# A change to a kernel

A Trainium2 kernel in Tile. Each change is traced through the code before it is run; then its result is given, and at the end why.

## The inputs

From the reference program:

~~~python
D_MODEL = 2048
BATCH = 1
SEQ = 256
DEPTH = 2
DEC_BATCH = 1
DEC_SEQ = 32
PAST_LEN = 512
CHUNK = 64
Q_BLOCK = 128
N_ATT_LAYERS = (DEPTH + 1) // 2
N_SSM_LAYERS = DEPTH // 2
H_FOX = 8
DH_FOX = D_MODEL // 16
W_FOX = H_FOX * DH_FOX
H_DIFF = 8
DK_DIFF = D_MODEL // 32
DV_DIFF = 2 * DK_DIFF
W_DIFF = H_DIFF * DV_DIFF
D_SSM = D_MODEL
GROUP_CH = 16
N_GROUPS = D_SSM // GROUP_CH
P_STATE = 64
EPS = 1e-6
NEG_INF = -1e30
FORGET_BIAS_INIT = 5.0
ALIBI_MAX_EXP = 8.0
ATT_SECTIONS = (W_FOX, W_FOX, W_FOX, H_FOX, W_FOX, H_DIFF * 2 * DK_DIFF, H_DIFF * 2 * DK_DIFF, W_DIFF, W_DIFF)
ATT_IN_COLS = 4 * W_FOX + H_FOX + 2 * H_DIFF * 2 * DK_DIFF + 2 * W_DIFF
kernel_name = 'hybrid_fox_diff_s5_stream_step'
_first_inputs = setup_inputs
_narrow_inputs = setup_inputs
~~~

The reference program's inputs, by name, type and shape:

~~~text
x_prompt: float32 [1, 256, 2048]
x_sample: float32 [1, 32, 2048]
cache_fox_k: float32 [1, 1, 512, 8, 128]
cache_fox_v: float32 [1, 1, 512, 8, 128]
cache_fox_logf: float32 [1, 1, 512, 8]
cache_diff_k: float32 [1, 1, 512, 8, 128]
cache_diff_v: float32 [1, 1, 512, 8, 128]
state_ssm_re: float32 [1, 1, 128, 64]
state_ssm_im: float32 [1, 1, 128, 64]
c_prompt: float32 [1, 2048]
c_sample: float32 [1, 2048]
norm_g: float32 [2, 2048]
w_mod: float32 [2, 2048, 6144]
b_mod: float32 [2, 6144]
w_in_att: float32 [1, 2048, 8200]
b_forget: float32 [1, 8]
w_out_att: float32 [1, 2048, 2048]
diff_lq1: float32 [1, 64]
diff_lk1: float32 [1, 64]
diff_lq2: float32 [1, 64]
diff_lk2: float32 [1, 64]
diff_subln_g: float32 [1, 128]
w_in_ssm: float32 [1, 2048, 4096]
ssm_a_re: float32 [1, 128, 64]
ssm_a_im: float32 [1, 128, 64]
ssm_b_re: float32 [1, 128, 64, 16]
ssm_b_im: float32 [1, 128, 64, 16]
ssm_c_re: float32 [1, 128, 16, 64]
ssm_c_im: float32 [1, 128, 16, 64]
ssm_d: float32 [1, 2048]
ssm_log_dt: float32 [1, 128]
w_glu: float32 [1, 2048, 2048]
b_glu: float32 [1, 2048]
w_out_ssm: float32 [1, 2048, 2048]
final_norm_g: float32 [2048]
~~~

## The kernel

This version passes the check below. Parts that the changes do not touch are left out, as marked.

~~~python
from contextlib import ExitStack
import numpy as np
import concourse.bass as bass
import concourse.tile as tile
from concourse import mybir
F32 = mybir.dt.float32
F32R = mybir.dt.float32r
AF = mybir.ActivationFunctionType
ALU = mybir.AluOpType
AXX = mybir.AxisListType.X
PSUM = bass.MemoryType.PSUM
DRAM = bass.MemoryType.DRAM
D = 2048
KT = D // 128
TP = 256
TS = 32
T = TP + TS
PAST = 512
H = 8
LC = 8
NJ = T // LC
JP = TP // LC
EPS = 1e-6
NEG = 1e30
MAGIC = 12582912.0
GELU_C = 0.7978845608028654
N_IN = 8200
COL = dict(qf=0, kf=1024, vf=2048, f=3072, zf=3080, qd=4104, kd=5128, vd=6152, zd=7176)
NST = 4
NHL = 2
class Plan:
    LINK = 0.1
    def __init__(self):
        self.at = dict(pe=0.0, act=0.0, dve=0.0, pool=0.0, sp=0.0, dma=0.0)
        self.written = {}
        self.read = {}
        self.base = {}
        self.last = 0.0
    @staticmethod
    def span(ap):
        dims = list(ap.ap)
        lo = ap.offset % dims[0][0] if dims[0][0] else ap.offset
        hi = lo
        for st, n in dims[1:]:
            if st < 0:
                lo += st * (n - 1)
            else:
                hi += st * (n - 1)
        return ap.tensor.name, lo, hi
    def note(self, book, ap, t):
        name, lo, hi = self.span(ap)
        L = book.setdefault(name, [])
        L.append((lo, hi, t))
        if len(L) > 64:
            del L[:32]
    def when(self, book, ap):
        name, lo, hi = self.span(ap)
        return max([t for a, b, t in book.get(name, ()) if a <= hi and lo <= b], default=0.0)
    def run(self, eng, cost, outs, ins, tail=0.0):
        t = self.at[eng]
        for a in ins:
            t = max(t, self.when(self.written, a) + self.LINK)
        for a in outs:
            t = max(t, self.base.get(a.tensor.name, 0.0), self.when(self.written, a), self.when(self.read, a))
        self.at[eng] = t + cost
        end = t + cost + tail
        for a in ins:
            self.note(self.read, a, end)
        for a in outs:
            self.note(self.written, a, end)
        self.last = max(self.last, end)
        return end
    def done(self, name):
        return max([x[2] for x in self.read.get(name, ())] + [x[2] for x in self.written.get(name, ())] + [0.0])
class Engine:
    def __init__(self, eng, name, plan):
        self.eng, self.name, self.plan = eng, name, plan
    def __getattr__(self, fn):
        f = getattr(self.eng, fn)
        def call(*a, **k):
            aps = [x for x in a if hasattr(x, "tensor")]
            out = k.get("out", aps[0] if aps else None)
            ins = [x for x in a if hasattr(x, "tensor") and x is not out]
            outs = [out]
            for n, x in k.items():
                if n == "accum_out" and x is not None:
                    outs.append(x)
                elif n != "out" and hasattr(x, "tensor"):
                    ins.append(x)
            self.cost(fn, out, ins, outs, k)
            return f(*a, **k)
        return call
    def cost(self, fn, out, ins, outs, k):
        p = self.plan
        n = 1
        for d in out.shape[1:]:
            n *= d
        if fn == "dma_start":
            t = max([p.when(p.written, a) for a in ins] + [p.at[self.name], p.base.get(out.tensor.name, 0.0)])
            p.at[self.name] = t + (0.45 if self.name != "pool" else 1.0)
            size = n * out.shape[0] * 4 / 360e3
            p.at["dma"] = max(p.at["dma"], t + 0.6) + size
            end = p.at["dma"] + 2.0
            p.note(p.written, out, end)
            for a in ins:
                p.note(p.read, a, end)
            p.last = max(p.last, end)
            return
        if self.name == "pe":
            r = ins[1] if len(ins) > 1 else ins[0]
            w = 1
            for d in r.shape[1:]:
                w *= d
            c = w * 0.00042 * (1 if r.dtype == F32R else 4) if fn == "matmul" else 0.107
            if fn == "matmul" and r.dtype != F32R and out.shape[0] <= 32:
                c /= 4
            c += 0.003
        elif self.name == "act":
            c = n * 0.000833 + 0.1 + (0.1 if len(outs) > 1 else 0)
        elif self.name == "dve":
            c = 0.07 + n * (0.00055 if fn in ("tensor_scalar", "tensor_copy", "memset") else 0.00105)
# ... lines 122 to 124 left out
class Pool:
    def __init__(self, pool, bufs, plan):
        self.pool, self.bufs, self.plan, self.ring = pool, bufs, plan, {}
    def tile(self, shape, dtype, name, tag=None):
        t = self.pool.tile(shape, dtype, tag=tag, name=name) if tag else self.pool.tile(shape, dtype, name=name)
        r = self.ring.setdefault(tag or name, [])
        if len(r) >= self.bufs:
            self.plan.base[t.tensor.name] = self.plan.done(r.pop(0))
        r.append(t.tensor.name)
        return t
class Keys(dict):
    def __init__(self, plan):
        self.plan = plan
    def add(self, key):
        self[key] = self.plan.last
class Tasks:
    MARGIN = 0.3
    BACKLOG = 4.0
    def __init__(self, plan):
        self.tasks = []
        self.plan = plan
        self.forced = False
    def add(self, gen, front=False, at=0.0):
        t = [gen, at]
        if front:
            self.tasks.insert(0, t)
        else:
            self.tasks.append(t)
        return t
    def step(self, n, force=False):
        p = self.plan
        done = 0
        for t in list(self.tasks):
            if done >= n:
                break
            if not force and p.at["pe"] < t[1]:
                continue
            if not force and max(p.at["act"], p.at["dve"]) > p.at["pe"] + self.BACKLOG:
                break
            p.last = 0.0
            try:
                r = next(t[0])
            except StopIteration:
                self.tasks.remove(t)
                done += 1
                continue
            if p.last or r != "w":
                t[1] = p.last + self.MARGIN - (r if isinstance(r, float) else 0.0)
                done += 1
        return done
    def until(self, cond, n=4):
        idle = 0
        while not cond():
            if self.step(n):
                idle = 0
                continue
            self.forced = True
            moved = self.step(1, force=True)
            self.forced = False
            idle = 0 if moved else idle + 1
            assert idle < 50, "side work waits for the main stream"
def build(tc, I, O):
    nc = tc.nc
    plan = Plan()
    pe, act, dve, pool, sp = (Engine(e, n, plan) for e, n in (
        (nc.tensor, "pe"), (nc.scalar, "act"), (nc.vector, "dve"), (nc.gpsimd, "pool"), (nc.sync, "sp")))
    def tpool(stack, name, bufs, **kw):
        return Pool(stack.enter_context(tc.tile_pool(name=name, bufs=bufs, **kw)), bufs, plan)
    with ExitStack() as ctx:
        const = tpool(ctx, "const", 1)
        wst = tpool(ctx, "wst", NST)
        whl = tpool(ctx, "whl", NHL)
        actp = tpool(ctx, "actp", 4)
        mxp = tpool(ctx, "mxp", 1)
# ... lines 199 to 202 left out
        earlyp = tpool(early, "earlyp", 1, side="right")
        side = Tasks(plan)
        ready = Keys(plan)
        banks = {"s0": 0.0, "s1": 0.0, "s2": 0.0}
        def mm(out, lhsT, rhs, start=True, stop=True):
            pe.matmul(out, lhsT=lhsT, rhs=rhs, start=start, stop=stop, skip_group_check=True)
        def TT(o, a, b, op, eng=dve):
            eng.tensor_tensor(o, a, b, op=op)
        def tsc(o, a, s1, s2=None, op0=ALU.mult, op1=ALU.add, eng=dve):
            if s2 is None:
                eng.tensor_scalar(out=o, in0=a, scalar1=s1, scalar2=None, op0=op0)
            else:
                eng.tensor_scalar(out=o, in0=a, scalar1=s1, scalar2=s2, op0=op0, op1=op1)
        bank_of = {}
        def take(shape, name):
            b = min(banks, key=banks.get)
            del banks[b]
            t = pside.tile(shape, F32, tag=b, name=name)
            bank_of[id(t)] = (b, t)
            return t
        def give(*ts):
            for t in ts:
                banks[bank_of.pop(id(t))[0]] = plan.done(t.tensor.name)
        def room(n=1):
            while sum(side.forced or t <= plan.at["pe"] for t in banks.values()) < n or len(banks) < n:
                yield "w"
        def wait(*keys):
            while not all(k in ready and (side.forced or ready[k] <= plan.at["pe"]) for k in keys):
                yield "w"
        def need(*keys):
            side.until(lambda: all(k in ready for k in keys))
        def cload(name, shape, p=const, eng=pool):
            t = p.tile(list(shape), F32, name="c_" + name)
            eng.dma_start(t, I[name])
            return t
# ... lines 238 to 242 left out
        ones = const.tile([128, 128], F32, name="ones")
        dve.memset(ones, 1.0)
        mhalf = const.tile([128, 1], F32, name="mhalf")
        dve.memset(mhalf, -0.5)
        modT = const.tile([128, 2, 48, 2], F32, name="modT")
        gate = const.tile([128, 2, KT, 2], F32, name="gate")
        scl = const.tile([128, 2, KT, 2], F32, name="scl")
        cs = earlyp.tile([128, KT, 32], F32, name="cs")
        dve.memset(cs, 0.0)
        th0 = earlyp.tile([128, KT, 2], F32, name="th0")
        act.activation(th0, cT, AF.Tanh, scale=0.5)
        tsc(th0, th0, 0.5, 0.5)
        TT(cs[:, :, 0:2], cT, th0, ALU.mult)
        nrm = const.tile([128, 3], F32, name="nrm")
        diag = const.tile([128, T], F32, name="diag")
        def rms_bcast(parts):
            ps = take([128, 512], "rms_ps")
            for i, t0 in enumerate((0, 128, T - 128)):
                for j, s in enumerate(parts):
                    mm(ps[:, i:i + 1], s[:, t0:t0 + 128], ones[:, 0:1], start=j == 0, stop=j == len(parts) - 1)
            tsc(nrm, ps[:, 0:3], 1.0 / D, EPS)
            pool.tensor_tensor(nrm, nrm, mhalf[:, 0:1].to_broadcast([128, 3]), op=ALU.pow)
            for i, (t0, c0, n) in enumerate(((0, 0, 128), (128, 0, 128), (256, 96, 32))):
                tsc(diag[:, t0:t0 + n], ident[:, c0:c0 + n], nrm[:, i:i + 1])
            give(ps)
            out = take([128, T], "rstd_ps")
            mm(out, ones, diag)
            return out
        jobs = []
        st_of, hl_of = {}, {}
        pos = dict(load=0, run=0)
        swap = {}
        def pump():
            while pos["load"] < len(jobs):
                k = swap.get(pos["load"], pos["load"])
                j = jobs[k]
                if j["kind"] == "fn":
                    j["fn"]()
                else:
                    if len(st_of) >= NST:
                        break
                    t = wst.tile([128, 4, 512], F32, tag="w", name="w")
                    sp.dma_start(t, j["src"])
                    st_of[k] = t
                pos["load"] += 1
        def split_one(k):
            st = st_of.pop(k)
            hi = whl.tile([128, 4, 512], F32R, tag="hi", name="hi")
            lo = whl.tile([128, 4, 512], F32R, tag="lo", name="lo")
            act.copy(hi, st)
            TT(lo, st, hi.bitcast(F32), ALU.subtract)
            hl_of[k] = (hi, lo)
        mod_gen = [None]
        def run_jobs(upto, n_side):
            while pos["run"] < upto:
                t = pos["run"]
                j = jobs[t]
                pump()
                ahead, k = 0, t
                while k < len(jobs) and ahead < NHL:
                    if jobs[k]["kind"] == "main":
                        if k not in hl_of and k in st_of:
                            split_one(k)
                            pump()
                        ahead += 1
                    k += 1
                if j.get("before"):
                    j["before"]()
                if j["kind"] == "main":
                    hi, lo = hl_of.pop(t)
                    g, c = j["group"], j["chunk"]
                    xh, xl = act_t[j["stage"], c]
                    first, last = j["first"], j["last"]
                    for n in range(4):
                        if first:
                            g["ps"][n] = pm.tile([128, 512], F32, tag="m", name="m")
                        ps = g["ps"][n]
                        for k in range(4):
                            a = hi[:, k, n * 128:(n + 1) * 128]
                            b = lo[:, k, n * 128:(n + 1) * 128]
                            mm(ps[:, 0:T], a, xh[:, k, :], start=first and k == 0, stop=False)
                            mm(ps[:, 0:T], a, xl[:, k, :], start=False, stop=False)
                            mm(ps[:, 0:T], b, xh[:, k, :], start=False, stop=last and k == 3)
                        if last:
                            plan.last = 0.0
                            g["evac"](n, ps[:, 0:T], c)
                        side.step(n_side)
                elif j["kind"] == "mod":
                    st = st_of[t]
                    m = j["mod"]
                    if j["i"] == 0:
                        if mod_gen[0] is not None:
                            side.until(lambda: "sb_free" in mod_gen[0])
                        m["ps"] = pside.tile([128, 512], F32, tag="mod", name="mod_ps")
                    for q in range(4):
                        mm(m["ps"][32 * q:32 * q + 32, :], cs[:, 4 * j["i"] + q, :], st[:, q, :],
                           start=j["i"] == 0, stop=j["i"] == 3)
                    del st_of[t]
                    if j["i"] == 3:
                        prev, mod_gen[0] = mod_gen[0], m
                        side.add(mod_fin(m, prev), True)
                    side.step(n_side)
                plan.last = plan.at["pe"]
                if j.get("key"):
                    ready.add(j["key"])
                pos["run"] = t + 1
        def mod_fin(m, prev):
            l, s = m["l"], m["s"]
            if prev:
                yield from wait(("mod", prev["l"], prev["s"]))
            sb = earlyp.tile([128, 512], F32, tag="modsb", name="modsb")
            act.copy(sb, m["ps"])
            m["sb_free"] = True
            yield
            yield from room()
            o = take([128, 4, 2], "modT_ps")
            for q in range(4):
                mm(o[:, q, :], sb[:, q * 128:(q + 1) * 128], sel[:, 0:2])
            sl = modT[:, l, 4 * s:4 * s + 4, :]
            TT(sl, o, bmodT[:, l, 4 * s:4 * s + 4].unsqueeze(2).to_broadcast([128, 4, 2]), ALU.add)
            give(o)
            q0 = 4 * (s % 4)
            if s // 4 == 1:
                dve.scalar_tensor_tensor(scl[:, l, q0:q0 + 4, :], sl, 1.0,
                                         gT[:, l, q0:q0 + 4].unsqueeze(2).to_broadcast([128, 4, 2]),
                                         op0=ALU.add, op1=ALU.mult)
            elif s // 4 == 2:
                tsc(gate[:, l, q0:q0 + 4, :], sl, 0.5 if l == 0 else 0.125)
            ready.add(("mod", l, s))
            yield
        def mod_jobs(l, s):
            m = dict(l=l, s=s)
            return [dict(kind="mod", mod=m, i=i,
                         src=I["w_mod"][l, 512 * i:512 * i + 512, 512 * s:512 * s + 512].rearrange(
                             "(k p) n -> p k n", p=128)) for i in range(4)]
        def main_job(wname, col0, c, group, stage, first=None, last=None, **kw):
            return dict(kind="main", group=group, chunk=c, stage=stage,
                        src=I[wname][512 * c:512 * c + 512, col0:col0 + 512].rearrange("(k p) n -> p k n", p=128),
                        first=c == 0 if first is None else first, last=c == 3 if last is None else last, **kw)
        def new_group(evac):
            return dict(ps=[None] * 4, evac=evac)
        act_t = {}
        def act_chunk(stage, c):
            hi = actp.tile([128, 4, T], F32R, tag="ah", name="ah")
            lo = actp.tile([128, 4, T], F32R, tag="al", name="al")
            act_t[stage, c] = (hi, lo)
            return hi, lo
        def act_split(stage, prev, keys, src, after=None):
            for c in range(4):
                yield from wait(("free", prev, c), *keys(c))
                hi, lo = act_chunk(stage, c)
                s = src(c)
                for i in range(0, 4, 2):
                    act.copy(hi[:, i:i + 2, :], s[:, i:i + 2, :])
                    TT(lo[:, i:i + 2, :], s[:, i:i + 2, :], hi[:, i:i + 2, :].bitcast(F32), ALU.subtract)
                ready.add((stage, c))
                if after:
                    after(c)
                yield
        PARTS = (("p", 0, TP), ("s", TP, T))
        MX = mxp.tile([128, 20, T], F32, name="MX")
        def slot(k):
            return k if k < 12 else k + 4
# ... lines 406 to 410 left out
        ssq = s0.tile([128, T], F32, name="ssq")
        rstd0 = s0.tile([128, T], F32, name="rstd0")
        wf = s0.tile([128, KT, 32], F32, name="wf")
        fsum = pc.tile([128, T], F32, name="fsum")
        def x_load():
            for i in range(4):
                sp.dma_start(MX[:, 4 * i:4 * i + 4, :], I["xT"][:, 4 * i:4 * i + 4, :])
        def x_stats():
            for k in range(KT):
                sq = s0.tile([128, T], F32, tag=f"hf{k % 2}", name="sq")
# ... lines 421 to 428 left out
            ps = rms_bcast([ssq])
            act.copy(rstd0, ps)
            give(ps)
            ready.add("rstd0")
            yield
        def h0_chunk(c):
            yield from wait("rstd0", ("mod", 0, 4 + c), ("mod", 0, c))
            hi, lo = act_chunk("h0", c)
            hfs = []
            for i in range(4):
                k = 4 * c + i
                t = s0.tile([128, T], F32, tag=f"ht{k % 2}", name="ht")
                hf = s0.tile([128, T], F32, tag=f"hf{i}", name="hf")
                hfs.append(hf)
                TT(t, MX[:, k, :], rstd0, ALU.mult)
                for b, (_, a0, a1) in enumerate(PARTS):
                    tsc(hf[:, a0:a1], t[:, a0:a1], scl[:, 0, k, b:b + 1], modT[:, 0, k, b:b + 1])
                act.copy(hi[:, i, :], hf)
                TT(lo[:, i, :], hf, hi[:, i, :].bitcast(F32), ALU.subtract)
                if c:
                    yield
# ... lines 450 to 457 left out
            if c == 0:
                act.copy(fsum, fps)
            else:
                TT(fsum, fps, fsum, ALU.add)
# ... lines 462 to 465 left out
        NPT = 24
        par_d = dram.tile([128, 64, NPT], F32, name="par_d")
        w1_d = dram.tile([KT, 128, 2, 4, 128], F32, name="w1_d")
        bb_d = dram.tile([128, 64, 2, 16], F32, name="bb_d")
        def views(PT):
            return dict(apr=PT[:, :, 0:9], api=PT[:, :, 9:18], a8x=PT[:, :, 18:20], fr=PT[:, :, 20],
                        fi=PT[:, :, 21], nfi=PT[:, :, 22], a8r=PT[:, :, 8])
        def disc(V, spt):
            def tt(n):
                return spt.tile([128, 64], F32, name="d_" + n)
# ... lines 476 to 478 left out
            eb = spt.tile([128, 1], F32, name="d_eb")
# ... lines 480 to 489 left out
            tsc(n_, n_, MAGIC, op0=ALU.add)
            tsc(n_, n_, MAGIC, op0=ALU.subtract)
            c1 = 6.28125
            c2 = float(np.float32(np.floor((2 * np.pi - c1) * 2 ** 21) / 2 ** 21))
# ... lines 494 to 509 left out
            for k in range(2, 9):
                p, q = k // 2, k - k // 2
                TT(s1, apr[:, :, p], apr[:, :, q], ALU.mult)
                TT(s2, api[:, :, p], api[:, :, q], ALU.mult)
                TT(apr[:, :, k], s1, s2, ALU.subtract)
                TT(s1, apr[:, :, p], api[:, :, q], ALU.mult)
                TT(s2, api[:, :, p], apr[:, :, q], ALU.mult)
# ... lines 517 to 524 left out
            yield
            tsc(r, apr[:, :, 1], 1.0, op0=ALU.subtract)
            ni = api[:, :, 1]
            TT(dt, r, ar, ALU.mult)
# ... lines 529 to 532 left out
            TT(mg, r, ai, ALU.mult)
            TT(dt, dt, mg, ALU.subtract)
            TT(fi, dt, s1, ALU.mult)
            tsc(nfi, fi, -1.0)
            ready.add("disc")
            yield
        def bbar(V, i, raw, p):
            o = p.tile([128, 4, 2, 16], F32, tag="bb%d" % (i % 2), name="bb")
            t = p.tile([128, 4, 2, 16], F32, tag="bbt", name="bbt")
            def f(a):
                return a[:, 4 * i:4 * i + 4].unsqueeze(2)
            TT(o, raw, f(V["fr"]).unsqueeze(3).to_broadcast([128, 4, 2, 16]), ALU.mult, pool)
            TT(t[:, :, 0, :], raw[:, :, 1, :], f(V["nfi"]).to_broadcast([128, 4, 16]), ALU.mult, pool)
            TT(t[:, :, 1, :], raw[:, :, 0, :], f(V["fi"]).to_broadcast([128, 4, 16]), ALU.mult, pool)
            TT(o, o, t, ALU.add, pool)
            return o
        def table(V, i, m, nk, parts, p, tag):
            out = []
            for ri, (a, b, op) in enumerate(parts):
                v = p.tile([128, 4, nk, 16], F32, tag=f"{tag}{ri}", name="v")
                t = p.tile([128, 4, nk, 16], F32, tag="tmpv", name="tmpv")
                for j, (o, (pw, mi)) in enumerate(((v, a), (t, b))):
                    TT(o, V[pw][:, 4 * i:4 * i + 4, 0:nk].unsqueeze(3).to_broadcast([128, 4, nk, 16]),
                       m[:, :, mi, :].unsqueeze(2).to_broadcast([128, 4, nk, 16]), ALU.mult,
                       dve if ri and j else pool)
                if op is None:
                    dve.scalar_tensor_tensor(v, v, -1.0, t, op0=ALU.mult, op1=ALU.subtract)
                else:
                    TT(v, v, t, op, pool)
# ... lines 562 to 564 left out
        def w1_build():
            yield from wait("rstd0")
            yield
            PT = s0.tile([128, 64, NPT], F32, name="PT0")
            V = views(PT)
# ... lines 570 to 573 left out
            for i in range(KT):
                for k in range(i, min(i + 2, KT)):
                    if k not in raws:
                        raws[k] = s0.tile([128, 4, 2, 16], F32, tag="raw%d" % (k % 2), name="raw")
# ... lines 578 to 581 left out
                bb = bbar(V, i, raws[i], s0)
                vs = yield from table(V, i, bb, 8, ((("apr", 0), ("api", 1), ALU.subtract),
                                                    (("apr", 1), ("api", 0), ALU.add)), s0, "v%d" % (i % 2))
                side.add(w1_store(i, vs, bb), at=plan.last)
        def w1_store(i, vs, bb):
            yield
            W1 = s0.tile([128, 2, 4, 128], F32, tag="W1%d" % (i % 2), name="W1")
            for ri in range(2):
                yield from room()
                ps = take([128, 4, 128], "w1_ps")
                for g in range(4):
                    pe.transpose(ps[:, g, :], vs[ri][:, g].rearrange("p k c -> p (k c)"), ident)
                yield
                act.copy(W1[:, ri], ps)
                give(ps)
                yield
# ... lines 598 to 604 left out
        def start_evac(kind, b):
            s = 128 ** -0.5 if kind == "qf" else 1.0
            def ev(n, ps, c):
                if n == 0 and c == 0:
                    qkv[kind, b] = qkvp.tile([128, 4, T], F32, tag="qkv", name="qkv")
                t = qkv[kind, b][:, n, :]
                if c == 0:
                    act.activation(t, ps, AF.Copy, scale=s)
                else:
                    dve.scalar_tensor_tensor(t, ps, s, t, op0=ALU.mult, op1=ALU.add)
                if c == 3 and n == 3:
                    ready.add((kind, b))
            return ev
        def qkv_evac(kind, b):
            def ev(n, ps, c):
                if n == 0:
                    need(("read", "f", b))
                    qkv[kind, b] = qkvp.tile([128, 4, T], F32, tag="qkv", name="qkv")
                act.activation(qkv[kind, b][:, n, :], ps, AF.Copy, scale=0.125 if kind == "qd" else 1.0)
                if n == 3:
                    ready.add((kind, b))
            return ev
        def z_evac(base):
            def ev(n, ps, c):
                k = base + n
                t = sc.tile([128, T], F32, tag="zt", name="zt")
                act.activation(t, ps, AF.Tanh, scale=0.5)
                dve.scalar_tensor_tensor(MX[:, k, :], t, 1.0, ps, op0=ALU.add, op1=ALU.mult)
                if n == 3:
                    ready.add(("sz", base // 4))
            return ev
        Fq = pc.tile([128, 2, H], F32, name="Fq")
        Fqs = pc.tile([128, 2], F32, name="Fqs")
        Fp_d = dram.tile([H, TP], F32, name="Fp_d")
        Fs_d = dram.tile([H, PAST + TS], F32, name="Fs_d")
        def forget():
            def ft(n, w, tag):
                return sc.tile([H, w], F32, tag=tag, name="f_" + n)
# ... lines 643 to 667 left out
            TT(p, p, w, ALU.mult)
            dve.scalar_tensor_tensor(e, v, 0.0, p, op0=ALU.min, op1=ALU.subtract)
            dve.tensor_copy(lfp, e[:, 0:TP])
            dve.tensor_copy(lfs[:, PAST:], e[:, TP:T])
# ... lines 672 to 680 left out
            for i in range(2):
                pe.transpose(ps[:, i, :], Fp[:, 128 * i:128 * i + 128], ident[0:H, 0:H])
            dve.tensor_copy(Fq, ps)
            give(ps)
# ... lines 685 to 689 left out
        bfor, tri, smask, distP, subg = (pc.tile(list(n), F32, name="c_" + str(i)) for i, n in enumerate(
            ([H, 1], [128, 128], [128, TS], [128, 3 * 128], [128, 1])))
        nlam = pc.tile([128, 1], F32, name="nlam")
        def params():
# ... lines 694 to 698 left out
            lqk = s0.tile([128, 4, 64], F32, name="lqk")
            pool.dma_start(lqk, I["lqk"].unsqueeze(0).to_broadcast([128, 4, 64]))
            pr = s0.tile([128, 2, 64], F32, name="lampr")
            ls = pc.tile([128, 2], F32, name="lams")
# ... lines 703 to 706 left out
            act.activation(ls, ls, AF.Exp)
            dve.scalar_tensor_tensor(nlam, ls[:, 1:2], -0.2, ls[:, 0:1], op0=ALU.add, op1=ALU.subtract)
            yield
        BATCHES = [(kd, b) for kd in "fd" for b in range(2)]
        VR, VS, CK, CV = {}, {}, {}, {}
        left = {}
        def part_done(kd, b, what):
            left[kd, b] = left.get((kd, b), 5) - 1
            if left[kd, b] == 0:
                ready.add(("done", kd, b))
        def s_read(kd, b):
            left["s", kd, b] = left.get(("s", kd, b), 6) - 1
            if left["s", kd, b] == 0:
                ready.add(("read", kd, b))
        def vrow_lane():
            for n, (kd, b) in enumerate(BATCHES):
# ... lines 723 to 726 left out
                VR[kd, b] = vr.tile([128, 2, 512], F32, tag="VR", name="VR")
                VS[kd, b] = vr.tile([TS, 512], F32, tag="VS", name="VS")
                for h in range(4):
                    yield from room()
                    ps = take([128, 3, 128], "vt_ps")
                    for i in range(2):
                        pe.transpose(ps[:, i, :], vT[:, h, 128 * i:128 * i + 128], ident)
                    pe.transpose(ps[0:TS, 2, :], vT[:, h, TP:T], ident)
                    yield
                    act.copy(VR[kd, b][:, :, 128 * h:128 * h + 128], ps[:, 0:2, :])
                    act.copy(VS[kd, b][:, 128 * h:128 * h + 128], ps[0:TS, 2, :])
                    give(ps)
                    ready.add(("vr", kd, b, h))
# ... lines 740 to 747 left out
        def put_p(hh, kd, orow, ln):
            yield from room()
            ps = take([128, 2, 128], "ot_ps")
            for i in range(2):
                pe.transpose(ps[:, i, :], orow[:, i, :], ident)
            k = hh + (8 if kd == "d" else 0)
            yield
# ... lines 755 to 762 left out
        def pt_pv(P, kd, b, h, ln):
            yield from room()
            ps = take([128, 3, 128], "pt_ps")
            for i in range(3):
                pe.transpose(ps[:, i, :], P[:, 128 * i:128 * i + 128], ident)
            yield
            PT = sc.tile([128, 3, 128], F32, tag="PT%d" % ln, name="PT")
            act.copy(PT, ps)
            give(ps)
            yield
# ... lines 773 to 776 left out
            mm(ps[:, 0, :], PT[:, 0, :], v[0])
            mm(ps[:, 1, :], PT[:, 1, :], v[0], stop=False)
            mm(ps[:, 1, :], PT[:, 2, :], v[1], start=False)
            return ps
        def fox_prompt(b, h, ln):
            hh = 4 * b + h
            q, k = qkv["qf", b], qkv["kf", b]
            Fb = sc.tile([128, TP], F32, tag="Fb%d" % ln, name="Fb")
            sp.dma_start(Fb, Fp_d[hh:hh + 1, :].to_broadcast([128, TP]))
            yield from room()
            S = take([128, 3 * 128], "S")
# ... lines 788 to 791 left out
            Fm = sc.tile([128, TP], F32, tag="PT%d" % ln, name="Fm")
            TT(Fm.rearrange("p (a c) -> p a c", a=2), Fb.rearrange("p (a c) -> p a c", a=2),
               tri.unsqueeze(1).to_broadcast([128, 2, 128]), ALU.add, pool)
            z = sc.tile([128, 3 * 128], F32, tag="z%d" % ln, name="z")
            yield
            for o, i, sub in ((0, 0, Fm[:, 0:128]), (128, 1, Fb[:, 0:128]), (256, 1, Fm[:, 128:256])):
                dve.scalar_tensor_tensor(z[:, o:o + 128], S[:, o:o + 128], Fq[:, i, hh:hh + 1], sub,
                                         op0=ALU.add, op1=ALU.subtract)
            give(S)
            nm = sc.tile([128, 2], F32, tag="nm%d" % ln, name="nm")
            dve.tensor_reduce(nm[:, 0:1], z[:, 0:128], axis=AXX, op=ALU.max, negate=True)
            dve.tensor_reduce(nm[:, 1:2], z[:, 128:384], axis=AXX, op=ALU.max, negate=True)
            yield
            sm = sc.tile([128, 2], F32, tag="sm%d" % ln, name="sm")
# ... lines 806 to 812 left out
            orow = sc.tile([128, 2, 128], F32, tag="Fb%d" % ln, name="orow")
# ... lines 814 to 820 left out
        def diff_prompt(b, h, ln):
# ... lines 822 to 825 left out
            S = [take([128, 3 * 128], "Sd%d" % m) for m in range(2)]
# ... lines 827 to 833 left out
            z = sc.tile([128, 2, 3 * 128], F32, tag="z%d" % ln, name="zd")
            nm = sc.tile([128, 2, 2], F32, tag="nm%d" % ln, name="nmd")
# ... lines 836 to 839 left out
            for i in range(2):
                dve.tensor_reduce(nm[:, i, :], z[:, :, tiles[i]], axis=AXX, op=ALU.max, negate=True)
            yield
            sm = sc.tile([128, 2, 2], F32, tag="smd%d" % ln, name="smd")
# ... lines 844 to 848 left out
            w = sc.tile([128, 2], F32, tag="wd%d" % ln, name="wd")
            r = sc.tile([128, 2, 2], F32, tag="r2%d" % ln, name="r2")
            r1 = sc.tile([128, 2], F32, tag="sm%d" % ln, name="r1")
# ... lines 852 to 860 left out
            orow = sc.tile([128, 2, 128], F32, tag="Fb%d" % ln, name="orow")
            ss = sc.tile([128, 2], F32, tag="nm%d" % ln, name="ss")
# ... lines 863 to 874 left out
        def sub_norm(ss, r1, n):
            tsc(ss, ss, 1.0 / 128, EPS, eng=pool)
            pool.tensor_tensor(ss, ss, mhalf[:, 0:1].to_broadcast([128, n]), op=ALU.pow)
            TT(r1, ss, r1, ALU.mult, pool)
        def prompt_lane(ln):
            for kd, b in BATCHES:
                if kd == "f":
                    yield from wait("F")
                yield from wait(("q" + kd, b), ("k" + kd, b))
                for h in (ln, ln + 2):
                    yield from (fox_prompt if kd == "f" else diff_prompt)(b, h, ln)
        def sample_lane():
            for n, (kd, b) in enumerate(BATCHES):
                ck = cache.tile([128, 4, PAST], F32, tag="CK", name="CK")
                cv = cache.tile([128, 4, 512], F32, tag="CV", name="CV")
                sp.dma_start(ck, I["k%sT" % kd][4 * b:4 * b + 4].rearrange("h d t -> d h t"))
                sp.dma_start(cv, I["cv" + kd][:, 512 * b:512 * b + 512].rearrange("(k p) c -> p k c", p=128))
                if kd == "f":
                    yield from wait("F")
                yield from wait(("q" + kd, b), ("k" + kd, b))
                yield from (fox_sample if kd == "f" else diff_sample)(b, ck, cv)
        def sample_scores(S, S2, q, k, ck, rows):
            for h in range(4):
                mm(S[32 * h:32 * h + 32, :], q[rows, h, TP:T], ck[rows, h, :])
            for h in range(4):
                mm(S2[32 * h:32 * h + 32, :], q[rows, h, TP:T], k[rows, h, TP:T])
        def sample_out(P, kd, b, cv, scale_fn):
# ... lines 902 to 904 left out
            for i in range(4):
                pe.transpose(ps[:, i, :], P[:, 128 * i:128 * i + 128], ident)
            pe.transpose(ps2, P[:, PAST:PAST + TS], ident)
            yield
            PT = sc.tile([128, 4, 128], F32, tag="bias_s", name="PTs")
            PT2 = sc.tile([TS, 128], F32, tag="PTs2", name="PTs2")
            act.copy(PT, ps)
            act.copy(PT2, ps2)
            give(ps, ps2)
            yield
# ... lines 915 to 917 left out
            for i in range(4):
                for h in range(4):
                    mm(o[32 * h:32 * h + 32, :], PT[:, i, 32 * h:32 * h + 32], cv[:, i, 128 * h:128 * h + 128],
                       start=i == 0, stop=False)
            for h in range(4):
                mm(o[32 * h:32 * h + 32, :], PT2[:, 32 * h:32 * h + 32], VS[kd, b][:, 128 * h:128 * h + 128],
                   start=False, stop=True)
            yield
            orow = sc.tile([128, 128], F32, tag="ors", name="ors")
# ... lines 927 to 930 left out
            ps = take([128, 4, TS], "ots_ps")
            pe.transpose(ps.rearrange("p h q -> p (h q)"), orow, ident)
            k0 = 4 * b + (8 if kd == "d" else 0)
            yield
# ... lines 935 to 943 left out
        def fox_sample(b, ck, cv):
            q, k = qkv["qf", b], qkv["kf", b]
            Fk = sc.tile([128, PAST + TS], F32, tag="bias_s", name="Fk")
# ... lines 947 to 954 left out
            z = sc.tile([128, PAST + TS], F32, tag="zs0", name="zs")
            for o, s, e in ((0, S, PAST), (PAST, S2, PAST + TS)):
                dve.scalar_tensor_tensor(z[:, o:e], s, Fqs[:, b:b + 1], Fk[:, o:e], op0=ALU.add, op1=ALU.subtract)
            give(S, S2)
            nm = sc.tile([128, 2], F32, tag="nms", name="nms")
            dve.tensor_reduce(nm[:, 0:1], z, axis=AXX, op=ALU.max, negate=True)
            yield
            act.activation(z, z, AF.Exp, bias=nm[:, 0:1], accum_out=nm[:, 1:2])
# ... lines 963 to 965 left out
            def scale(orow, o):
                act.activation(orow, o, AF.Copy, scale=nm[:, 1:2])
                return
                yield
            yield from sample_out(z, "f", b, cv, scale)
        def diff_sample(b, ck, cv):
            q, k = qkv["qd", b], qkv["kd", b]
            bi = sc.tile([128, PAST + TS], F32, tag="bias_s", name="bi")
            sp.dma_start(bi, I["biasS"][b])
            nm = sc.tile([128, 2], F32, tag="nms", name="nms")
            sm = sc.tile([128, 2], F32, tag="sms", name="sms")
            zz = [sc.tile([128, PAST + TS], F32, tag="zs%d" % m, name="zs") for m in range(2)]
            for m in range(2):
# ... lines 979 to 984 left out
                give(S, S2)
                dve.tensor_reduce(nm[:, m:m + 1], zz[m], axis=AXX, op=ALU.max, negate=True)
                yield
                act.activation(zz[m], zz[m], AF.Exp, bias=nm[:, m:m + 1], accum_out=sm[:, m:m + 1])
# ... lines 989 to 991 left out
            r = sc.tile([128, 2], F32, tag="rs", name="rs")
            w = sc.tile([128, 1], F32, tag="ws", name="ws")
# ... lines 994 to 997 left out
            def scale(orow, o):
                act.activation(orow, o, AF.Square, scale=r[:, 0:1], accum_out=nm[:, 0:1])
                yield
                sub_norm(nm[:, 0:1], r[:, 0:1], 1)
                yield
                act.activation(orow, o, AF.Copy, scale=r[:, 0:1])
# ... lines 1004 to 1006 left out
        late = [j for s in range(8, 12) for j in mod_jobs(0, s)] + [j for s in range(12) for j in mod_jobs(1, s)]
        jobs += modq[0][:2] + [dict(kind="fn", fn=x_load)] + modq[0][2:]
        swap.update({7: 9, 8: 7, 9: 8})
        for c in range(4):
            nxt = list(modq[c + 1]) if c < 3 else []
            for i, (kd, b, g) in enumerate(start_groups):
                jobs.append(main_job("w_in_att", COL[kd] + 512 * b, c, g, "h0", first=True, last=True))
                if i == 0:
                    jobs[-1]["before"] = (lambda c: lambda: need(("h0", c)))(c)
                jobs += nxt[:2]
                nxt = nxt[2:]
        rest0 = len(jobs)
        order = [(kd, b) for kd in ("zf", "zd") for b in range(2)] + [(kd, b) for b in range(2) for kd in ("qd", "kd", "vd")]
        for oi, (kd, b) in enumerate(order):
            g = new_group(z_evac((0 if kd == "zf" else 8) + 4 * b) if kd[0] == "z" else qkv_evac(kd, b))
            for c in range(4):
                jobs.append(main_job("w_in_att", COL[kd] + 512 * b, c, g, "h0"))
                if oi == len(order) - 1:
                    jobs[-1]["key"] = ("free", "h0", c)
                nl = 2 if len(jobs) % 5 == 0 else 1
                jobs += late[:nl]
                late = late[nl:]
        def op_evac(gi):
            def ev(n, ps, c):
                k = 4 * gi + n
                x1 = MX[:, slot(k), :].rearrange("p (s j) -> p s j", s=LC)
                if c == 2 and n == 0:
                    need(("x1in", gi))
                for b, (_, a0, a1) in enumerate(PARTS):
# ... lines 1036 to 1038 left out
                if c == 3:
                    sq = earlyp.tile([128, T], F32, tag="sq%d" % (k % 2), name="sq1")
# ... lines 1041 to 1049 left out
        ssq1 = const.tile([128, T], F32, name="ssq1")
        op0 = len(jobs)
        og = [new_group(op_evac(gi)) for gi in range(4)]
        for gi, c in [(gi, c) for gi in range(4) for c in range(3)] + [(gi, 3) for gi in range(4)]:
# ... lines 1054 to 1056 left out
            if gi == 3:
                jobs[-1]["key"] = ("free", "m0", c)
            if len(late) > 4:
                jobs += late[:1]
                late = late[1:]
        jobs += late
        op1 = len(jobs)
        def x_in(gi):
            s0_ = slot(4 * gi)
            sp.dma_start(MX[:, s0_:s0_ + 4, :], I["xP"][:, 4 * gi:4 * gi + 4, :])
            ready.add(("x1in", gi))
        def m0_after(c):
            if c < 3:
                x_in(c)
        def x_in3():
            x_in(3)
            return
            yield
        dve.memset(wf, 0.0)
        pump()
        side.add(x_stats())
        for c in range(4):
# ... lines 1079 to 1081 left out
        run_jobs(rest0, 3)
        side.until(lambda: not side.tasks)
        ps0.close()
        cache = tpool(pa, "cache", 1)
# ... lines 1086 to 1095 left out
        run_jobs(op0, 3)
        run_jobs(op1 - len(late) - 4, 3)
        need(("done", "d", 1), ("m0", 3))
        side.until(lambda: not side.tasks)
        pa.close()
        pd = ExitStack()
        sp1 = tpool(pd, "sp1", 1)
        sl2 = tpool(pd, "sl2", 2)
        NX = NJ + 2
        def pload(name, shape=(128, 64)):
            return cload(name, shape, sp1, sp)
        PT = sp1.tile([128, 64, NPT], F32, name="PT1")
        sp.dma_start(PT, par_d)
        V = views(PT)
        SZ = sp1.tile([128, KT, T], F32, name="SZ")
        X = sp1.tile([128, 32, 2, NX], F32, name="X")
# ... lines 1112 to 1117 left out
        sfin = sp1.tile([128, 64, 2, 2], F32, name="sfin")
        ud = dram.tile([KT, 128, T], F32, name="ud")
        yd = dram.tile([KT, 128, T], F32, name="yd")
        x1d = dram.tile([128, KT, T], F32, name="x1d")
        U = MX
        def h1_task():
            yield from wait("rstd1", *[("mod", 1, s) for s in range(8)])
            for c in range(4):
                hi, lo = act_chunk("h1", c)
                for i in range(4):
                    k = 4 * c + i
                    t = sl2.tile([128, LC, NJ], F32, tag="ht", name="ht1")
                    tf = t.rearrange("p s j -> p (s j)")
                    TT(tf, MX[:, slot(k), :], rstd1[0], ALU.mult)
                    for b, (j0, j1) in enumerate(((0, JP), (JP, NJ))):
                        tsc(t[:, :, j0:j1], t[:, :, j0:j1], scl[:, 1, k, b:b + 1], modT[:, 1, k, b:b + 1])
                    act.copy(hi[:, i, :], tf)
                    TT(lo[:, i, :], tf, hi[:, i, :].bitcast(F32), ALU.subtract)
                    if c:
# ... lines 1137 to 1142 left out
        def u_evac(gi):
            def ev(n, ps, c):
                k = 4 * gi + n
                if k == 0:
                    need(("h1", 3))
                act.copy(U[:, k, :], ps)
                if n == 3:
                    ready.add(("u", gi))
            return ev
        def z1_evac(gi):
            def ev(n, ps, c):
                k = 4 * gi + n
                t = sl.tile([128, T], F32, tag="zt", name="zt1")
                act.activation(t, ps, AF.Tanh, scale=0.5)
                dve.scalar_tensor_tensor(SZ[:, k, :], t, 1.0, ps, op0=ALU.add, op1=ALU.mult)
                if n == 3:
                    ready.add(("sz1", gi))
            return ev
        def state_in():
            for hf in range(2):
                if hf:
                    yield from wait("x0read")
                for i in range(8 * hf, 8 * hf + 8):
                    W1 = sl.tile([128, 2, 4, 128], F32, tag="W1", name="W1r")
                    sp.dma_start(W1, w1_d[i])
                    if i % 4 == 0:
# ... lines 1169 to 1172 left out
                        ug = sl.tile([128, 32, NJ], F32, tag="Ug", name="Ug")
# ... lines 1174 to 1194 left out
                for j in range(JP):
# ... lines 1196 to 1199 left out
                    t1 = sl3.tile([128, 32, 2, w], F32, tag="t1", name="t1")
                    t2 = sl3.tile([128, 32, 2, w], F32, tag="t2", name="t2")
# ... lines 1202 to 1214 left out
        NV = 3
        def out_tables():
            for i in range(KT):
# ... lines 1218 to 1221 left out
                raw = sl.tile([128, 4, 2, 16], F32, tag="raw%d" % (i % 2), name="raw1")
                bb = sl.tile([128, 4, 2, 16], F32, tag="bbr%d" % (i % 2), name="bbr")
# ... lines 1224 to 1226 left out
                bp = sl.tile([128, 4, 2, 2, 16], F32, tag="bp%d" % (i % 2), name="bp")
# ... lines 1228 to 1237 left out
        def in_chunks():
            for i in range(KT):
                yield from wait(("v2", i))
                yield from in_chunk(i, vt[i], bps.pop(i))
        def in_chunk(i, v2, bp):
# ... lines 1243 to 1250 left out
            kb = sl.tile([128, 8, 8, 16], F32, tag="kb", name="kb")
# ... lines 1252 to 1266 left out
        def state_out():
            for i in range(KT):
                yield from wait(("x", i // 8), ("v2", i))
                if i % 4 == 0:
                    Yg = sl.tile([128, 32, NJ], F32, tag="Yg", name="Yg")
# ... lines 1272 to 1297 left out
        def gelus():
            for i in range(4):
                yield from wait(("yd", i))
                yield from gelu(4 * i)
        def gelu(n0):
            yxs = {}
            for k in range(n0, n0 + 4):
                for kk in range(k, min(k + 2, n0 + 4)):
                    if kk not in yxs:
                        yxs[kk] = sl2.tile([128, T], F32, tag="ht", name="yx")
# ... lines 1308 to 1312 left out
                g1 = sl3.tile([128, T], F32, tag="g1", name="g1")
# ... lines 1314 to 1336 left out
        def glu_evac(gi):
            def ev(n, ps, c):
                k = 4 * gi + n
                t = sl.tile([128, T], F32, tag="zt", name="gt")
                act.activation(t, ps, AF.Tanh, scale=0.25, bias=hbglu[:, k:k + 1])
                dve.scalar_tensor_tensor(t, t, 1.0, U[:, k, :], op0=ALU.add, op1=ALU.mult)
                TT(SZ[:, k, :], t, SZ[:, k, :], ALU.mult)
                if n == 3:
                    sp.dma_start(MX[:, 4 * gi:4 * gi + 4, :], x1d[:, 4 * gi:4 * gi + 4, :])
                    ready.add(("glu", gi))
            return ev
        def fin_evac(gi):
            def ev(n, ps, c):
# ... lines 1350 to 1354 left out
                sq = sl3.tile([128, T], F32, tag="g1", name="sq2")
# ... lines 1356 to 1406 left out
def _slopes():
    return [2.0 ** -(h + 1) for h in range(H)]
# ... lines 1409 to 1432 left out
def host_in(x_prompt, x_sample, cache_fox_k, cache_fox_v, cache_fox_logf, cache_diff_k, cache_diff_v,
# ... lines 1434 to 1436 left out
    A = {}
    def ch(a):
        return a.reshape(a.shape[:-1] + (KT, 128))
    def grp(a):
        return a.reshape(64, 128).T
# ... lines 1442 to 1464 left out
    def ri(re, im):
        return np.stack([re, im], 2)
    def gp(a):
        return a.reshape(64, 128, -1).transpose(1, 0, 2)
# ... lines 1469 to 1476 left out
OUTS = dict(yT=(128, KT, T), kf=(H, 128, T), kd=(H, 128, T), vf=(T, H * 128), vd=(T, H * 128),
            logfT=(H, T), ssm=(128, 64, 2, 2))
def host_out(R):
    y = R["yT"].reshape(128, KT, LC, NJ).transpose(3, 2, 1, 0).reshape(T, D)
    res = {}
    def split(a):
        return a[None, None, :TP], a[None, None, TP:]
    fk = split(R["kf"].transpose(2, 0, 1))
# ... lines 1485 to 1488 left out
    s = R["ssm"]
    def st(r, w):
        return s[:, :, r, w].T.reshape(1, 1, 128, 64)
    out = [y[None, :TP], y[None, TP:]]
# ... lines 1493 to 1495 left out
def kernel(**inputs):
# ... lines 1497 to 1500 left out
    I = {n: nc.dram_tensor("in_" + n, a.shape, mybir.dt.from_np(a.dtype), kind="ExternalInput").ap()
         for n, a in arrays.items()}
    O = {n: nc.dram_tensor("out_" + n, s, F32, kind="ExternalOutput").ap() for n, s in OUTS.items()}
# ... lines 1504 to 1509 left out
~~~

## The check

Each version is built for the chip and then run in the instruction-level simulator with its race detector on. The run must end, and the outputs must be finite and agree with the reference within bounds. A version can fail by a data race, a semaphore race, a deadlock, NaN or inf, wrong values, a read of memory that it has not written, or a refusal by the build. The simulator fills memory that was never written with NaN and refuses most reads of bytes that still belong to an earlier tile. Tile gives a tile its slot at its first write; tiles of one tag take their slots in the order in which the code first writes them, while other ready work may be reordered; a deadlock over slots is found when the kernel is built.

## Change 1, to the kernel above

~~~diff
--- before.py
+++ after.py
@@ -285,30 +285,42 @@
                     sp.dma_start(t, j["src"])
                     st_of[k] = t
                 pos["load"] += 1
-        def split_one(k):
-            st = st_of.pop(k)
-            hi = whl.tile([128, 4, 512], F32R, tag="hi", name="hi")
-            lo = whl.tile([128, 4, 512], F32R, tag="lo", name="lo")
-            act.copy(hi, st)
-            TT(lo, st, hi.bitcast(F32), ALU.subtract)
-            hl_of[k] = (hi, lo)
+        split = dict(k=None, i=0)
+        def split_step(t, force=False):
+            k = split["k"]
+            if k is None:
+                k = t
+                while k < len(jobs) and (jobs[k]["kind"] != "main" or k in hl_of):
+                    k += 1
+                if k >= len(jobs) or k not in st_of or len(hl_of) >= NHL:
+                    return False
+            st = st_of[k]
+            if not force and plan.when(plan.written, st) > plan.at["pe"]:
+                return False
+            if split["k"] is None:
+                split["k"], split["i"] = k, 0
+                hl_of[k] = [whl.tile([128, 4, 512], F32R, tag=n, name=n) for n in ("hi", "lo")]
+            hi, lo = hl_of[k]
+            i = split["i"]
+            act.copy(hi[:, i, :], st[:, i, :])
+            TT(lo[:, i, :], st[:, i, :], hi[:, i, :].bitcast(F32), ALU.subtract)
+            split["i"] = i + 1
+            if i == 3:
+                del st_of[k]
+                split["k"] = None
+            return True
         mod_gen = [None]
         def run_jobs(upto, n_side):
             while pos["run"] < upto:
                 t = pos["run"]
                 j = jobs[t]
                 pump()
-                ahead, k = 0, t
-                while k < len(jobs) and ahead < NHL:
-                    if jobs[k]["kind"] == "main":
-                        if k not in hl_of and k in st_of:
-                            split_one(k)
-                            pump()
-                        ahead += 1
-                    k += 1
                 if j.get("before"):
                     j["before"]()
                 if j["kind"] == "main":
+                    while t not in hl_of or split["k"] == t:
+                        split_step(t, True)
+                        pump()
                     hi, lo = hl_of.pop(t)
                     g, c = j["group"], j["chunk"]
                     xh, xl = act_t[j["stage"], c]
@@ -326,6 +338,9 @@
                         if last:
                             plan.last = 0.0
                             g["evac"](n, ps[:, 0:T], c)
+                        if split_step(t + 1) and n < 2:
+                            split_step(t + 1)
+                        pump()
                         side.step(n_side)
                 elif j["kind"] == "mod":
                     st = st_of[t]
@@ -333,6 +348,7 @@
                     if j["i"] == 0:
                         if mod_gen[0] is not None:
                             side.until(lambda: "sb_free" in mod_gen[0])
+                        split_step(t)
                         m["ps"] = pside.tile([128, 512], F32, tag="mod", name="mod_ps")
                     for q in range(4):
                         mm(m["ps"][32 * q:32 * q + 32, :], cs[:, 4 * j["i"] + q, :], st[:, q, :],
~~~

### Trace

1. The hunks.
- Hunk 1 removes `split_one` and adds `split` and `split_step`. One [128, 512] row of `st` (pool `wst`, tag "w", NST = 4) is split per call into `hi`/`lo` (pool `whl`, tags "hi" and "lo", NHL = 2, [128, 4, 512] F32R). Allocation is gated by `len(hl_of) >= NHL`. `st_of[k]` is deleted only at `i == 3`.
- Hunk 1, second part, removes the look-ahead loop before `j["before"]()` and adds the forcing loop `while t not in hl_of or split["k"] == t`.
- Hunk 2 adds up to two `split_step(t + 1)` calls and a `pump()` inside the `n` loop, after the matmuls and `evac` of block `n`.
- Hunk 3 adds one `split_step(t)` at `j["i"] == 0` of a mod job, before `mod_ps` is allocated.
- No PSUM tile, semaphore or pool size changes.

2. Operands. `act.copy(hi[:, i, :], st[:, i, :])` is SBUF to SBUF on ScalarE, 128 partitions, 512 elements, at byte offset 2048·i. The `TT` reads `st[:, i, :]` and `hi[:, i, :].bitcast(F32)`, and both start at partition 0. The quadrant hang on the Trainium skill page "VectorE: DVE Perf Modes" needs two SBUF inputs that start in different quadrants, so it cannot arise here.

3. Is a weight tile read before all four rows are written? The matmuls read `hi[:, k, ...]` and `lo[:, k, ...]` for k = 0..3. The forcing loop leaves only when `t in hl_of` and `split["k"] != t`. `split["k"]` returns to None only at `i == 3`, after rows 0, 1, 2, 3 have been written. That line closes the question of unwritten rows.

4. Does the forcing loop end? With `force=True` the plan test is skipped. If `split["k"]` is another job, it is finished first. A False return needs `t not in st_of` or `len(hl_of) >= 2`. Splits are started in job order, so if t is absent from `hl_of`, no later main job is in it, and the length is 0. For `st_of`: at job t all earlier jobs have released their entries, and `pump()` at the top loads up to four. `swap` = {7: 9, 8: 7, 9: 8} only moves job 9 two places earlier, which takes one of four entries. Whether 9 is a main job depends on `modq[0]`, whose lines are left out. Job t is loaded in either case.

5. How many `hi` tiles are live at once? `hi, lo = hl_of.pop(t)` runs before the `n` loop, so the tile in use is not counted by `len(hl_of) >= NHL`. Number the main jobs A = t, B, C. Slot 0 holds A.
- Case 1, `hl_of` empty after the pop. n=0 gives rows B0, B1. n=1 gives B2, B3. At n=2 `split["k"]` is None, the search skips B (`k in hl_of`) and finds C. The length is 1 < 2, so C is allocated and row C0 is written. That is a third tile of tag "hi" with two slots, and it needs A's slot.
- A's tile is still read by the n=3 matmuls, which are traced after C0.
- Case 2, steady state with B complete and C absent. C starts at n=0, with three blocks of A's matmuls still to come.
- The old loop counted t itself in `ahead`, so it allowed only t and one more. That bound went with the removed block.

6. Is C reachable? It needs `k in st_of` and its load finished by plan time. `st_of` holds four entries, and mod jobs sit between main jobs. In the start phase the pattern is main, mod, mod, main, and so on. With t split, B = t+3 and `st_of` = {t+1, t+2, t+3, t+4}. After B's split the pump loads t+5, and C = t+6 is not loaded. There C is out of reach. Once `nxt` is used up (four mod jobs per chunk, none for c = 3), main jobs are adjacent. In the `order` phase one mod job and two mod jobs follow a main job in turn. At t, once B is split too, `st_of` holds three mod jobs and t+5, which is C, so C is loaded. After `late` shrinks, the jobs are all main. The plan charges one block 12 × (288 × 0.00042 + 0.003) ≈ 1.5 µs and a job about 6 µs. A load costs 1 MiB / 360e3 ≈ 2.9 µs plus 2.6 µs. Loads run ahead of TensorE, so the plan test passes for C in many of the more than 100 jobs.

7. Does the third tile deadlock by itself? C0's `act.copy` waits for the release of A's slot, which follows A's n=3 matmuls. Those matmuls need A's `hi`/`lo` (written), `xh`/`xl` (written before the job) and a slot of tag "m". The size of `pm` is left out. Tile gives slots at first write and may reorder other ready work, so the scheduler can place A's remaining matmuls and their `evac` ahead of C0. A's slot is then released, and the copy follows. A cycle needs something A's matmuls depend on that itself waits behind C0.

8. Candidates for that cycle.
- Tags "hi" and "lo": C0 is the latest tile, and B is already written. Nothing that A needs queues behind it.
- Tag "m": slots are freed by `evac` reads on ScalarE and VectorE. They depend on the matmuls, on `qkv`, `zt` and side-work tiles, and not on C.
- Tag "w": `st` of C is held until C3 runs, and loads pumped later wait for slots of earlier tiles. Mod jobs between A and C were loaded before C, apart from the swap. Their matmuls do not wait on C.
- Side work traced between C0 and A's last matmul uses `pside` banks and DMAs on `sp`. A weight load that waits for a slot has not been given one and is not ready, so other `sp` DMAs can pass it unless the order on `sp` is fixed.
- For the swap: job 9 is loaded before 7 and 8, and all three fit in four slots.

No data path from C0 back to A's matmuls appears in the printed lines.

9. Race on the reused slot? C's first write follows the release, which depends on all accessors of A, including the matmuls traced later under A's own name. Those matmuls read A's bytes before C owns them. The `st` reads are all traced before `del st_of[k]`, and the pump allocates only below four entries.

10. Hunk 3. `split_step(t)` on a mod job searches forward to a main job. No weight tile is in use then, so at most two are live. The mod job's `st` stays in `st_of` until its `del`. A split left half done at the end of `run_jobs` continues in the next call, since `wst` and `whl` belong to `ctx`.

11. Weighing. Values are the same elementwise split, done row by row. The one real fault candidate is the third "hi"/"lo" tile in a two-slot pool, first written before A's last reads in trace order. It deadlocks only if something that A's matmuls depend on itself waits behind C0. Step 8 found no dependency that forces this, because ready work may be placed first. The riskiest access is `act.copy(hi[:, i, :], st[:, i, :])` for C. It is ordered by the release of A's slot, and A's matmuls need nothing from C. The forecast is a pass, with a slot deadlock at build as the main alternative.

Verdict before the run: it passes the check (chance of passing: 62 in 100).

### Result

The version deadlocked.

~~~text
DeadlockException: Deadlock detected!
Tile hi_6950 (needed by I-6952, InstTensorCopy from kernel.py::91) is waiting for a slot of tag 'hi' (without tag= or offset=, a tile's tag is its name) of pool 'whl' (bufs=2); all of that tag's slots are held by hi_6793, hi_6862.
Tile w_6996 (needed by I-6997, InstDMACopy from kernel.py::91) is waiting for a slot of tag 'w' (without tag= or offset=, a tile's tag is its name) of pool 'wst' (bufs=4); all of that tag's slots are held by w_6847, w_6891, w_6901, w_6920.
If the tiles on a line above must be live at the same time, raise bufs= for their tag or give some of them another tag.
  line 1520, in kernel: with tile.TileContext(nc) as tc:
~~~

## Trying a fix

Step 5 of the trace found it. On its count, hi_6950 is C, hi_6862 is B, and hi_6793 is A, whose n=3 matmuls are traced later. The waiting w_6996 likely follows from C's stalled split. A must count in `len(hl_of) >= NHL` until its last matmul.

~~~diff
--- before.py
+++ after.py
@@ -322,5 +322,5 @@
                         split_step(t, True)
                         pump()
-                    hi, lo = hl_of.pop(t)
+                    hi, lo = hl_of[t]
                     g, c = j["group"], j["chunk"]
                     xh, xl = act_t[j["stage"], c]
@@ -339,4 +339,6 @@
                             plan.last = 0.0
                             g["evac"](n, ps[:, 0:T], c)
+                        if n == 3:
+                            del hl_of[t]
                         if split_step(t + 1) and n < 2:
                             split_step(t + 1)
~~~

Job t now stays in `hl_of` through all 48 matmuls, so its tile and one later tile fill NHL = 2, and a third is first written only after every reader of the oldest is traced. The same order holds for tag "w". The forcing loop still ends, because an unsplit t finds `hl_of` empty. The risk is a second fault in the new interleaving, such as a wait through left-out side work; it weighs little. Chance of passing: 88 in 100.

The patched version passed the check.

The patched version passed, and no run was made on a chip. That bears out the third live pair as the fault. It does not show what held job t's matmuls back, nor prove the reading of w_6996 and of hi_6793 and hi_6862 as A and B. The patch cures the fault. It gives up only splitting a second later job before job t's n=3 matmuls; the row-by-row split stays. No other printed place shows the slip.

## Why change 1 failed

The rule comes from the message: tiles of one tag that must be live at the same time may not outnumber `bufs`. `hl_of.pop(t)` took job t out of the count while its matmuls were still to be traced, so the gate let a third pair be written first on two slots.

The original kernel had the same `pop`. Its `ahead < NHL` loop counted t itself and ran before the matmuls, so a tile's first write was traced after the last read of the tile whose slot it needed.

The message does not print why job t's remaining matmuls could not run. Likely something they need was ordered behind the blocked write.

On a chip. The build stops while the instructions are being ordered, so no program exists and nothing reaches a chip.

The trace in hindsight. Step 5 counted "a third tile of tag "hi" with two slots", and step 6 showed it reachable. Step 7 dismissed it: "the scheduler can place A's remaining matmuls and their `evac` ahead of C0." That took for granted that a write blocked on a slot holds nothing back; "may be reordered" permits reordering and does not guarantee it. Step 8 searched for a data path from C0 to A's matmuls, found none in the printed lines, and took that as safety. Its remark that other `sp` DMAs can pass a waiting load counts on reordering in the same way, and the message neither confirms nor refutes it. Step 6 also counted "four mod jobs per chunk". `h0_chunk` waits for two mod keys of four jobs each, so eight is the likely number, `modq` being left out; the step's finding that C is reachable does not rest on that count. The printed code gave the sign: the removed loop kept first writes behind last reads in trace order. Step 11 should have ranked three tiles on two slots above the hoped-for order.

To carry over. When a change moves a tile's first write into the loop that still reads an earlier tile of the same tag, count the live tiles in trace order, including one already popped from the bookkeeping dict, against `bufs`. If the count exceeds `bufs`, the build depends on the scheduler placing the older tile's remaining reads first; treat that as a likely slot deadlock and do not rely on reordering.
